# A change to a kernel

A Trainium2 kernel in raw Bass. Each change is traced through the code before it is run; then its result is given, and at the end why.

## The inputs

From the reference program:

~~~python
D_MODEL = 1024
BATCH = 1
SEQ = 256
DEPTH = 2
CHUNK = 64
N_MIXERS = 2
HEAD_SIZE = 64
N_HEADS = D_MODEL // HEAD_SIZE
D_FF = 4 * D_MODEL
CONV_WIDTH = 3
D_DECAY_LORA = 64
D_AAA_LORA = 64
D_MV_LORA = 32
D_GATE_LORA = 160
N_CONV_LAYERS = (DEPTH + 1) // 2
N_RWKV_LAYERS = DEPTH // 2
N_VRES = max(N_RWKV_LAYERS - 1, 0)
N_MOD = 6
NORM_EPS = 1e-6
GN_EPS = 64e-5
Q_BLOCK = 128
HEAD_DIM = 64
A_HEADS = D_MODEL // HEAD_DIM
A_KV_HEADS = 4
IDX_HEADS = 8
IDX_DIM = 64
TOPK_MAX = 256
B_HEADS = D_MODEL // HEAD_DIM
D_FF_2 = 4 * D_MODEL
ROPE_THETA = 10000.0
EPS = 1e-6
N_A = DEPTH // 2
N_B = DEPTH - N_A
A_Q = A_HEADS * HEAD_DIM
A_KV = A_KV_HEADS * HEAD_DIM
A_QI = IDX_HEADS * IDX_DIM
A_IN = A_Q + 2 * A_KV + A_QI + IDX_DIM + IDX_HEADS
A_SPLITS = [A_Q, A_Q + A_KV, A_Q + 2 * A_KV, A_Q + 2 * A_KV + A_QI, A_Q + 2 * A_KV + A_QI + IDX_DIM]
B_QK = B_HEADS * HEAD_DIM
B_KV_IN = 2 * B_QK + B_HEADS
_drawn_inputs = setup_inputs
def setup_inputs(seed=0):
    out = dict(first_inputs(seed))
    for name, value in second_inputs(seed + 1).items():
        if name != "x":
            out[name + "_2"] = value
    return out
def setup_inputs(seed=0):
    import zlib
    import numpy as np
    out = dict(_drawn_inputs(seed))
    spreads = {}
    factors = {'rw_w1': 6.603,
     'rw_w2': 5.769,
     'rw_a0': 2.797,
     'rw_a1': 3.127,
     'rw_a2': 2.884,
     'rw_ln_w': 2.964,
     'rw_ln_b': 4.306,
     'g_kv_2': 29.45,
     'g_attn_b_2': 28.976,
     'g_mlp_2': 4.816,
     'g_final_2': 30.468}
    for name, (base, spread) in spreads.items():
        noise = np.random.default_rng([zlib.crc32(name.encode()), seed]).standard_normal(out[name].shape)
        drawn = base * np.exp(spread * noise) if base else spread * noise
        out[name] = __import__('jax').numpy.asarray(drawn.astype(out[name].dtype))
    for name, factor in factors.items():
        out[name] = (out[name] * factor).astype(out[name].dtype)
    return out
~~~

## The kernel

This version passes the check below. Parts that the changes do not touch are left out, as marked.

~~~python
import itertools
from contextlib import ExitStack
import concourse.bass as bass
import numpy as np
from concourse import mybir
ALU = mybir.AluOpType
ACT = mybir.ActivationFunctionType
F32 = mybir.dt.float32
F32R = mybir.dt.float32r
AX_X = mybir.AxisListType.X
P = 128
SEQ = 256
D = 1024
KT = D // P
# ... lines 15 to 18 left out
HEADS = D // HD
# ... lines 20 to 23 left out
UC = 256
# ... lines 25 to 36 left out
VEC_C, VEC_FINAL, VEC_GA, VEC_GKV, VEC_GB, VEC_GMLP, VEC_GFIN = 256, 264, 272, 280, 288, 296, 312
N_VEC = 320
# ... lines 39 to 86 left out
def build(nc, A, out):
    with ExitStack() as ctx:
# ... lines 89 to 103 left out
        FM = [P, KT, SEQ]
# ... lines 105 to 108 left out
        w_hi = [new(f"w_hi{i}", [P, KT, UC], F32R) for i in range(2)]
        w_lo = [new(f"w_lo{i}", [P, KT, UC], F32R) for i in range(2)]
# ... lines 111 to 115 left out
        h_hi, h_lo = h_both[:, :, 0, :], h_both[:, :, 1, :]
        z_hi, z_lo = (at(n, FM, o, F32R) for n, o in zip(("z_hi", "z_lo"), act_off[2:]))
# ... lines 118 to 127 left out
        vecT = new("vecT", [P, N_VEC])
# ... lines 129 to 147 left out
        QUERY = (slice(0, P), slice(P, PACK))
# ... lines 149 to 250 left out
        un_pair = ctx.enter_context(nc.psum_tensor("un", [P, 2, 2, SEQ], F32))
        side_pair = ctx.enter_context(nc.psum_tensor("side", [P, 2, 2, SEQ], F32))
        un = [un_pair[:, i, :, :] for i in range(2)]
# ... lines 254 to 307 left out
        A_K, A_V, A_QI, A_KI = D, D + 256, D + 512, D + 1024
        KI_COLS = HD + IDX_HEADS
        U_KI = add([(0, KI_COLS, cols(w_in_a, A_KI, KI_COLS)[0][2]), (KI_COLS, P, cols(w_in_a, A_QI, P - KI_COLS)[0][2])])
# ... lines 311 to 319 left out
        U_F = add([(0, HEADS, cols(w_kv, 2 * D, HEADS)[0][2]), (HEADS, 32, cols(w_kv, 0, 32 - HEADS)[0][2])])
# ... lines 321 to 325 left out
        B_Q, B_K, B_V = (lambda j: 1 + j), (lambda j: 5 + 2 * j), (lambda j: 6 + 2 * j)
# ... lines 327 to 350 left out
        V_MLP = [13]
        V_RKV = V_MLP[0] + 16
        V_MLP.append(V_RKV + 12)
        V_A = V_MLP[1] + 16
        V_MLP.append(V_A + 9)
        V_B = V_MLP[2] + 16
        V_MLP.append(V_B + 13)
        Z_CONV, Z_MLP0, Z_RW, Z_MLP1, Z_A, Z_MLP2, Z_B, Z_MLP3 = 0, 4, 20, 24, 40, 44, 60, 64
        def zf_count(zc):
            return zc + 1 - UPD * sum(zc >= z for z in (Z_RW, Z_A, Z_B))
        Z_MLP = [Z_MLP0, Z_MLP1, Z_MLP2, Z_MLP3]
        N_CONV, N_MLP0, N_RW, N_MLP1, N_FIN1, N_A, N_MLP2, N_B, N_MLP3, N_OUT = range(10)
# ... lines 363 to 369 stand in the diff
        landed = [sem(f"unit_landed{i}") for i in range(NSTAGE)]
        hi_made, lo_made, unit_done, un_free = (sem(n) for n in ("hi_made", "lo_made", "unit_done", "un_free"))
        VEC_DMAS = 2
        def freed(v):
            return v + 1
        TURNED = (N_CONV, N_MLP0, N_RW, N_MLP1, N_A, N_MLP2, N_B, N_MLP3)
        def xs_of(n):
            return xs_rw if n == N_RW else xs_sq
        def sq_base(n):
            return 4 * (n if n < N_A else n - 1)
        def x_done(n):
            return 4 * (n if n < N_A else n - 1)
# ... lines 382 to 384 left out
        def sums_of(n):
            return N_FIN1 if n == N_A else n
        def x_piece(m, a, n):
            return m[:, a, HALF * n:HALF * (n + 1)]
        DEFERRED = (N_A, N_MLP2, N_B, N_MLP3)
# ... lines 390 to 430 left out
        def ada_sums(s):
            return un[0] if s in (1, LAST_SET) else misc
        def ada_turns(s):
            return un[0][:, 0, :] if s == LAST_SET else stat_ps[:, s % 2, :]
# ... lines 435 to 456 left out
        def pair_banks(b, p):
            return (acc[0], acc[1]) if p < (PAIRS_BESIDE if b else A_BESIDE) else (un[0], un[1])
        four_banks = (acc[3], acc[2], acc[3], un[0])
# ... lines 460 to 470 left out
        def _(sp):
            def load_unit(u):
                if u >= NSTAGE:
                    sp.wait_ge(lo_made, 2 * (u - NSTAGE + 1))
# ... lines 475 to 536 left out
        xs_low_made, xs_high_made, turned, first_done = (sem(n) for n in ("xs_low_made", "xs_high_made", "turned", "first_done"))
# ... lines 538 to 540 left out
        full_made, h_hi_made, h_lo_made = (sem(n) for n in ("full_made", "h_hi_made", "h_lo_made"))
# ... lines 542 to 565 left out
        def _(pool):
# ... lines 567 to 578 left out
            for m in range(KT):
                pool.wait_ge(mix_hi, m + 1)
                G.tensor_tensor(h_lo[:, m, :], mixf[:, m % 4, :], h_hi[:, m, :].bitcast(F32), ALU.subtract).then_inc(mix_lo, 1)
# ... lines 582 to 594 left out
            def build_ar(s):
                if s == 2:
                    pool.wait_ge(lo_made, 2 * (BESIDE_SLOT[1] + 1))
# ... lines 598 to 654 left out
            for r in range(N_ROPE):
                n = 1 if r == ROPE_KI else 2
                pool.wait_ge(un_free, freed(V_A + ROPE_USE[r]))
# ... lines 658 to 661 left out
                if r in (ROPE_K, ROPE_Q, ROPE_Q + 1):
                    u = U_QA + 1 + r - ROPE_K
                    pool.wait_ge(rope_done, r + 1)
                    pool.wait_ge(lo_made, 2 * u)
                    for s in range(2):
                        pool.wait_ge(hi_made, 2 * u + s + 1)
                        for kt in range(KT // 2 * s, KT // 2 * (s + 1)):
                            ins = G.tensor_tensor(w_lo[u % 2][:, kt, :], stage[u % NSTAGE][:, kt, :], w_hi[u % 2][:, kt, :].bitcast(F32), ALU.subtract)
                        ins.then_inc(lo_made, 1)
# ... lines 671 to 679 left out
        def _(act):
            A_ = nc.scalar.activation
            def split_half(u, s):
                if u >= NU:
                    return
                n = unit_cols(u)
                if s == 0:
                    act.wait_ge(landed[u % NSTAGE], 32 * (u // NSTAGE + 1))
                    if u >= 2:
                        act.wait_ge(unit_done, u - 1)
                half = W_HALF[s]
                if u == U_F:
                    A_(four_of(w_hi[u % 2], half), four_times(stage[u % NSTAGE], half), ACT.Copy).then_inc(hi_made, 1)
                    return
                A_(w_hi[u % 2][:, half, 0:n], stage[u % NSTAGE][:, half, 0:n], ACT.Copy).then_inc(hi_made, 1)
            def split(u):
                split_half(u, 0)
                split_half(u, 1)
# ... lines 698 to 751 left out
            def squares(n, k):
                square(sums_of(n), k)
                if n == N_A:
# ... lines 755 to 761 left out
                A_(ss_log, ss_all, ACT.Ln, bias=eps_norm, scale=1.0 / D).then_inc(log_done, QT)
                act.wait_ge(log_done, QT * n + QT)
                A_(root, ss_log, ACT.Exp, scale=-0.5).then_inc(root_ready, QT)
            def tiles_high(n, tiles, dst, gain_):
                for t in tiles:
# ... lines 767 to 774 stand in the diff
                    split_half(u + 4, 0)
                    tiles_high(n, range(4), h_hi, gain_)
                    split_half(u + 4, 1)
                    tiles_high(n, range(4, KT), h_hi, gain_)
                    split(u + 5)
                    return
                split(u + 2)
                split(u + 3)
                squares(n, 0)
# ... lines 784 to 789 stand in the diff
                squares(n, 3)
                if n == N_A:
# ... lines 792 to 800 stand in the diff
                    if between is not None and t in (1, 4):
                        split_half(between, t // 4)
                    act.wait_ge(turned, KT * TURNED.index(n) + t + 1)
                    g = gain_[:, t:t + 1]
                    if t % 2:
# ... lines 806 to 808 left out
                    A_(h_hi[:, t, :], tmp[:, t, :], ACT.Copy).then_inc(h_hi_made, 1)
                if later is not None:
# ... lines 811 to 815 left out
            def z_split(zc, j):
                act.wait_ge(zf_ready, zf_count(zc))
                A_(z_hi[:, 2 * j:2 * j + 2, :], zf[zc % 2][:], ACT.Copy).then_inc(z_hi_made, 1)
            def evac(u, v, dst, scale=1.0):
                act.wait_ge(unit_done, u + 1)
                A_(dst, un[v % 2][:], ACT.Copy, scale=scale).then_inc(un_free, 1)
            def mlp(m, n_next, gain_next=None):
                u, v, zc = U_MLP[m], V_MLP[m], Z_MLP[m]
                for g in range(GROUPS):
                    for j in range(UPD):
                        uu = u + 2 * UPD * g + j
                        if m == 0:
                            act.wait_ge(unit_done, uu + 1)
                            A_(relu_b[j % 2][:], un[(v + j) % 2][:], ACT.Relu).then_inc(relu_ready, 1)
                        else:
                            act.wait_ge(unit_done, uu + 1)
# ... lines 832 to 835 left out
                        else:
                            split_half(uu + 2, 0)
                            z_split(zc + UPD * g + j, j)
                            split_half(uu + 2, 1)
# ... lines 840 to 843 left out
                        if g == 0 and m >= 2:
# ... lines 845 to 848 left out
                            elif j == 2:
# ... lines 850 to 855 left out
                    elif n_next in DEFERRED:
# ... lines 857 to 859 left out
            def copy_set(i):
                if i is None:
# ... lines 862 to 872 left out
            A_(small[:, 8:16], vecT[:, VEC_C:VEC_C + KT], ACT.Exp, scale=-1.0).then_inc(silu_e, 1)
# ... lines 874 to 878 left out
            for j in range(12):
                if j < 8:
                    dst = (b_gate if j < 4 else tmp)[:, 2 * (j % 4):2 * (j % 4) + 2, :]
                    evac(U_CONV_IN + j, V_CONV + j, dst)
# ... lines 883 to 891 left out
            mix_dst = (h_hi, z_hi, h_hi)
# ... lines 893 to 919 left out
            def lora2_outs(half):
                for n in range(4):
# ... lines 922 to 924 left out
                    A_(rw_a[:, t, :], acc[n // 2][:, n % 2, :], ACT.Sigmoid, bias=vecT[:, VEC_A0 + t:VEC_A0 + t + 1]).then_inc(lora2_out, 1)
                    A_(rw_c[:, t, :], acc[2 + n // 2][:, n % 2, :], ACT.Sigmoid, bias=vecT[:, VEC_W0 + t:VEC_W0 + t + 1]).then_inc(lora2_out, 1)
# ... lines 927 to 937 left out
            for j in range(8):
                dst = (rw_k, rw_r)[j // 4]
# ... lines 940 to 974 left out
            def cross_operands(s, half):
                if half == 0:
                    act.wait_ge(built, s + 1)
                    if s == 0:
                        act.wait_ge(lo_made, 2 * (BESIDE_SLOT[1] + 1))
# ... lines 980 to 982 left out
            def value_evac(j, bank):
                act.wait_ge(unit_done, U_RWV + j + 1)
                act.wait_ge(sem("rw_ready"), 2)
                A_(rw_v[:, 2 * j:2 * j + 2, :], bank[:], ACT.Copy).then_inc(un_free, 1)
# ... lines 987 to 1000 left out
            def rw_split(j):
# ... lines 1002 to 1006 left out
                A_(z_hi[:, 2 * j:2 * j + 2, :], rw_k[:, 2 * j:2 * j + 2, :], ACT.Copy).then_inc(z_hi_made, 1)
# ... lines 1008 to 1026 left out
            for slot in range(SLOTS + 1):
                for n, (step, s, j, q) in enumerate(wkv_steps(slot)):
                    if step == "gram":
                        act.wait_ge(v_done, s + 1)
                        act.wait_ge(lo_made, 2 * (BESIDE_SLOT[0] + 1))
                        A_(v_tok[SLOT_SET[s]][:, q, :, :], half_bank(un[q], 1), ACT.Copy).then_inc(tok_out, 1)
# ... lines 1033 to 1035 left out
                    elif step == "t1":
                        act.wait_ge(t1_done, 10 * s + 2 * (j - 1) + q + 1)
                        A_(t1[:, q, :, :], half_bank(acc[q], 0), ACT.Copy).then_inc(t1_out, 1)
                        if j == 1:
                            act.wait_ge(tok_done, s + 1)
                            A_(bk_tok[SLOT_SET[s]][:, q, :, :, :].rearrange("p b c s -> p (b c s)"), flat(un[q]), ACT.Copy).then_inc(tok_out, 1)
# ... lines 1042 to 1091 left out
            def four_high(b, j):
                act.wait_ge(pv_done, b + 2 * j + 2)
                A_(z_hi[:, 2 * j:2 * j + 2, :], four_banks[j][:], ACT.Copy).then_inc(z_hi_made, 1)
            def rope_load(u, v, r, n, scale=1.0):
                act.wait_ge(unit_done, u + 1)
                if r >= 2:
                    act.wait_ge(rope_done, r - 1)
                A_(rope_in[r % 2][:, 0:n, :], un[v % 2][:, 0:n, :], ACT.Copy, scale=scale).then_inc(un_free, 1)
# ... lines 1100 to 1118 left out
            act.wait_ge(unit_done, U_VA + 1)
# ... lines 1120 to 1161 left out
            def value_out(m):
                j = (m - B_V(0)) // 2
                act.wait_ge(unit_done, U_F + m + 1)
                act.wait_ge(rms_ready, QT * N_B + QT)
                act.wait_ge(un_free, freed(V_B + m - 1))
# ... lines 1167 to 1202 left out
        def _(dve):
# ... lines 1204 to 1210 left out
            def split_half(u, s):
                if u >= NU:
                    return
                n = unit_cols(u)
                dve.wait_ge(hi_made, 2 * u + s + 1)
                half = W_HALF[s]
                if u == U_F:
                    V.tensor_tensor(four_of(w_lo[u % 2], half), four_times(stage[u % NSTAGE], half), four_of(w_hi[u % 2], half).bitcast(F32),
                                    ALU.subtract).then_inc(lo_made, 1)
                    return
                V.tensor_tensor(w_lo[u % 2][:, half, 0:n], stage[u % NSTAGE][:, half, 0:n], w_hi[u % 2][:, half, 0:n].bitcast(F32),
                                ALU.subtract).then_inc(lo_made, 1)
            def split(u):
                split_half(u, 0)
                split_half(u, 1)
# ... lines 1226 to 1251 left out
            def both_rms(n, dst):
# ... lines 1253 to 1258 left out
                V.scalar_tensor_tensor(out=dst, in0=root_sq, scalar=1.5, in1=root, op0=ALU.add, op1=ALU.mult).then_inc(rms_ready, QT)
                dve.wait_ge(rms_ready, QT * n + QT)
            def tiles_low(n, tiles, hi, lo, gain_):
                for t in tiles:
                    dve.wait_ge(h_hi_made, H_BASE[n] + h_lows(n, t, hi is z_hi))
                    V.scalar_tensor_tensor(out=lo[:, t, :], in0=raw_tile(t), scalar=gain_[:, t:t + 1], in1=hi[:, t, :].bitcast(F32),
                                           op0=ALU.mult, op1=ALU.subtract).then_inc(h_lo_made, 1)
            def norm_split(n, gain_, shift, later=None, between=None):
                base = H_BASE[n]
                def full(t):
                    dve.wait_ge(turned, KT * TURNED.index(n) + t + 1)
                    V.tensor_scalar(tmp[:, t, :], turned_tile(t), gain_[:, t:t + 1], shift[:, t:t + 1], ALU.mult, ALU.add).then_inc(full_made, 1)
                full(0)
                for t in range(KT):
                    if t % 2 and t + 1 < KT:
                        full(t + 1)
                    if between is not None and t == 2:
                        split_half(between, 0)
                    if t == 5:
                        split_half({N_CONV: 0, N_MLP0: U_MLP[0], N_MLP1: U_MLP[1]}[n], 1)
                    dve.wait_ge(h_hi_made, base + t + 1)
                    V.tensor_tensor(h_lo[:, t, :], tmp[:, t, :], h_hi[:, t, :].bitcast(F32), ALU.subtract).then_inc(h_lo_made, 1)
                if later is not None:
                    split(later)
            def z_split(zc, j):
                dve.wait_ge(z_hi_made, zc + 1)
                V.tensor_tensor(z_lo[:, 2 * j:2 * j + 2, :], zf[zc % 2][:], z_hi[:, 2 * j:2 * j + 2, :].bitcast(F32),
                                ALU.subtract).then_inc(z_lo_made, 1)
            def residual(n, k, row, weight=None):
                a, h = pieces(n)[k]
                y, old = flat(acc[2 * h + a]), x_piece(x, a, h)
                if weight is not None:
                    V.scalar_tensor_tensor(out=old, in0=y, scalar=weight[:, a:a + 1], in1=old, op0=ALU.mult, op1=ALU.add).then_inc(x_ready, 1)
                    return
                if row is not None:
# ... lines 1294 to 1298 left out
            def last_residuals(u, n, row, between=None, weight=None):
                if u != U_RWO:
                    split(u + 2)
                dve.wait_ge(unit_done, u + (3 if u == U_RWO else 2))
# ... lines 1303 to 1306 left out
                if between is not None:
                    between()
                if n in TURNED:
                    dve.wait_ge(first_done, LAST.index(u) + 1)
                    residual(n, 2, row, weight)
                    split_half(u + 4, 0)
                    dve.wait_ge(unit_done, u + 4)
                    residual(n, 3, row, weight)
                    if n == N_RW:
                        split_half(u + 4, 1)
# ... lines 1317 to 1321 left out
                for a in range(QT):
                    if a == 0:
                        dve.wait_ge(first_done, LAST.index(u) + 1)
                    else:
                        dve.wait_ge(unit_done, u + 4)
# ... lines 1327 to 1336 left out
            def input_piece(n, k, row, weight):
                s_ = sums_of(n)
                residual(s_, k, row, weight)
                if n == N_A:
# ... lines 1341 to 1345 left out
            def last_deferred(u, n, gain_, row=None, weight=None):
                if u in (U_OA, U_OB):
                    dve.wait_ge(unit_done, u + 3)
                    input_piece(n, 0, row, weight)
                    input_piece(n, 1, row, weight)
                    split_half(u + 4, 0)
                    dve.wait_ge(first_done, LAST.index(u) + 1)
                    input_piece(n, 2, row, weight)
                    tiles_low(n, range(2), h_hi, h_lo, gain_)
                    dve.wait_ge(unit_done, u + 4)
                    input_piece(n, 3, row, weight)
                    tiles_low(n, range(2, 4), h_hi, h_lo, gain_)
                    split_half(u + 4, 1)
                    tiles_low(n, range(4, KT), h_hi, h_lo, gain_)
                    split(u + 5)
                    return
                split(u + 2)
                dve.wait_ge(unit_done, u + 2)
                input_piece(n, 0, row, weight)
                input_piece(n, 1, row, weight)
# ... lines 1366 to 1390 stand in the diff
                    for j in range(UPD):
                        uu = u + 2 * UPD * g + j
                        k = zc + UPD * g + j
                        if m == 0:
                            dve.wait_ge(relu_ready, UPD * g + j + 1)
                            V.scalar_tensor_tensor(out=zf[k % 2][:], in0=un[(v + j) % 2][:], scalar=0.0, in1=relu_b[j % 2][:],
# ... lines 1397 to 1408 left out
                        else:
                            split_half(uu + 2, 0)
                            z_split(k, j)
                            split_half(uu + 2, 1)
# ... lines 1413 to 1434 left out
            V.tensor_copy(vecT[:], flat(un[0])[:, 0:N_VEC]).then_inc(un_free, 1)
# ... lines 1436 to 1438 left out
            V.tensor_tensor(c_silu, vecT[:, VEC_C:VEC_C + KT], small[:, 24:32], ALU.mult).then_inc(silu_ready, 1)
            dve.wait_ge(silu_ready, 1)
            V.tensor_copy(c_rep[:], c_silu.unsqueeze(2).to_broadcast([P, KT, 32])).then_inc(rep_ready, 1)
            def add_set(i):
                if i is None:
# ... lines 1444 to 1449 left out
                V.tensor_tensor(by_block(mods[s // 6][:, c0:c0 + 8]), turned_set, by_block(vecT[:, VEC_ADA_B + 8 * s:VEC_ADA_B + 8 * s + 8]),
# ... lines 1451 to 1468 left out
            def mod_gain(layer, sub):
                link(V.scalar_tensor_tensor(out=gain[:, 2 * layer + sub, :], in0=mods[layer][:, 24 * sub + 8:24 * sub + 16], scalar=1.0,
                                            in1=vecT[:, VEC_NORM_G + 8 * (2 * layer + sub):VEC_NORM_G + 8 * (2 * layer + sub) + 8],
# ... lines 1472 to 1479 left out
            conv_w = [vecT[:, VEC_CONV_W + 8 * k:VEC_CONV_W + 8 * k + 8] for k in range(3)]
            for j in range(12):
# ... lines 1482 to 1484 left out
                else:
                    k = j - 8
                    t0 = 2 * k
                    dve.wait_ge(unit_done, U_CONV_IN + j + 1)
                    dve.wait_ge(un_free, freed(V_CONV + 7))
                    V.tensor_tensor(u_pad[:, t0:t0 + 2, 2:PADT], un[(V_CONV + j) % 2][:], tmp[:, t0:t0 + 2, :], ALU.mult).then_inc(un_free, 1)
# ... lines 1491 to 1559 left out
            for j in range(8):
                if j == 4:
                    dve.wait_ge(unit_done, U_RWK + 4)
# ... lines 1563 to 1595 left out
            dve.wait_ge(lo_made, 2 * (BESIDE_SLOT[0] + 1))
            def beside_steps(slot, n):
# ... lines 1598 to 1603 left out
                if slot == 0 and n == 23:
                    dve.wait_ge(unit_done, U_RWV + 4)
# ... lines 1606 to 1609 left out
            def rw_split(j):
                dve.wait_ge(z_hi_made, Z_RW + j + 1)
                t = slice(2 * j, 2 * j + 2)
                V.tensor_tensor(z_lo[:, t, :], rw_k[:, t, :], z_hi[:, t, :].bitcast(F32), ALU.subtract).then_inc(z_lo_made, 1)
# ... lines 1614 to 1696 left out
            def rope(r, n, dst, bank=misc):
# ... lines 1698 to 1700 left out
                V.tensor_tensor(dst, dst, rope_c[:, 0:n, :], ALU.add).then_inc(rope_done, 1)
# ... lines 1702 to 1737 left out
            def scores(qt):
                dst = score[:, QUERY[qt]]
# ... lines 1740 to 1783 left out
            for p in range(PAIRS):
# ... lines 1785 to 1791 left out
                if p in (2, 4):
                    dve.wait_ge(lo_made, 2 * (U_QA + 4))
# ... lines 1794 to 1799 left out
            dve.wait_ge(unit_done, U_F + 1)
            dve.wait_ge(root_row_out, 1)
            V.tensor_tensor(f_z[:], un[V_B % 2][:, 0, :], root_row, ALU.mult).then_inc(un_free, 1)
            dve.wait_ge(un_free, freed(V_B))
# ... lines 1804 to 1813 left out
            def query_key_out(m):
                dve.wait_ge(unit_done, U_F + m + 1)
                dve.wait_ge(un_free, freed(V_B + m - 1))
# ... lines 1817 to 1848 left out
        def _(pe):
            MM = nc.tensor.matmul
            def three(out, hi_l, lo_l, hi_r, lo_r, start, stop):
                MM(out, hi_l, hi_r, start=start, stop=False, skip_group_check=True)
                MM(out, hi_l, lo_r, start=False, stop=False, skip_group_check=True)
                return MM(out, lo_l, hi_r, start=False, stop=stop, skip_group_check=True)
# ... lines 1855 to 1857 left out
            def unit(u, bank, xs, ready=None, tokens=False, first=True, last=True, kts=range(KT)):
                xh, xl = xs
                wh, wl = w_hi[u % 2], w_lo[u % 2]
                for kt in kts:
                    if kt % (KT // 2) == 0:
                        pe.wait_ge(lo_made, 2 * u + kt // (KT // 2) + 1)
                    if ready is not None:
                        ready(kt)
                    for m in range(2):
                        s = first and kt == 0 and m == 0
                        if tokens:
                            q = slice(P * m, P * m + P)
                            ins = three(bank[:, m, :], xh[:, kt, q], xl[:, kt, q], wh[:, kt, :], wl[:, kt, :], s, last and kt == KT - 1)
                        else:
                            c = slice(P * m, P * m + P)
                            ins = three(bank[:, m, :], wh[:, kt, c], wl[:, kt, c], xh[:, kt, :], xl[:, kt, :], s, last and kt == KT - 1)
                if kts[-1] == KT - 1:
                    ins.then_inc(unit_done, 1)
            def up_unit(u, pair, ready=None):
                wh, wl = w_hi[u % 2], w_lo[u % 2]
                for kt in range(KT):
                    if kt % (KT // 2) == 0:
                        pe.wait_ge(lo_made, 2 * u + kt // (KT // 2) + 1)
                    if ready is not None:
                        ready(kt)
                    for m in range(2):
                        c = slice(P * m, P * m + P)
                        MM(pair[:, m, :, :], wh[:, kt, c], h_both[:, kt, :, :], start=(kt == 0), stop=False, skip_group_check=True)
                    for m in range(2):
                        c = slice(P * m, P * m + P)
                        ins = MM(pair[:, m, 0, :], wl[:, kt, c], h_hi[:, kt, :], start=False, stop=(kt == KT - 1), skip_group_check=True)
                ins.then_inc(unit_done, 1)
            def wide_unit(u, j, ready=None, first=True, last=True, blocks=range(QT), rows=range(KT // 2)):
                h, k = j // 2, j % 2
                wh, wl = w_hi_wide[u % 2], w_lo_wide[u % 2]
                for a in blocks:
                    y, q = flat(acc[2 * h + a]), slice(P * a, P * a + P)
                    for i in rows:
                        kt = KT // 2 * k + i
                        if a == 0:
                            if i % 2 == 0:
                                pe.wait_ge(lo_made, 2 * u + i // 2 + 1)
                            if ready is not None:
                                ready(kt)
                        MM(y, z_hi[:, kt, q], wh[:, i, :], start=(first and kt == 0), stop=False, skip_group_check=True)
                        MM(y, z_hi[:, kt, q], wl[:, i, :], start=False, stop=False, skip_group_check=True)
                        ins = MM(y, z_lo[:, kt, q], wh[:, i, :], start=False, stop=(last and kt == KT - 1), skip_group_check=True)
                    if a == 0 and last and j == 3 and kt == KT - 1:
                        ins.then_inc(first_done, 1)
                if blocks[-1] == QT - 1 and rows[-1] == KT // 2 - 1:
                    ins.then_inc(unit_done, 1)
# ... lines 1909 to 1935 left out
            def unread(bank, n):
                for _ in range(n):
                    MM(flat(bank), ident, const[0][:, 0:2 * SEQ], start=True, stop=True)
            def keep_warm(v, n):
                free_bank(v)
                unread(un[v % 2], n)
            def turn_raw(n, tiles):
                half = 2 if tiles[0] == 0 else 4
                if n == N_A:
# ... lines 1945 to 1947 left out
                if tiles[0] == 0 and n == N_A:
                    pe.wait_ge(row_out, 4)
                for t in tiles:
                    for a in range(QT):
                        ins = nc.tensor.transpose(raw_tile(t)[:, P * a:P * a + P], (xs_sq if n == N_A else x)[:, a, P * t:P * t + P], ident)
# ... lines 1953 to 1956 left out
                ins.then_inc(root_row_done, 1)
            def last_units(u, ready, first=True, turn=None):
                for j in range(UPD):
                    if j == UPD - 1 and turn is not None:
                        turn_raw(turn, range(4))
# ... lines 1962 to 1973 stand in the diff
                        turn_next(n, kt)
                return ready
            def z_ready(zc):
                return lambda kt: pe.wait_ge(z_lo_made, zc + kt // 2 + 1) if kt % 2 == 0 else None
            def ada_products(k):
# ... lines 1979 to 2015 left out
            def mlp(m, n):
                u, v, zc = U_MLP[m], V_MLP[m], Z_MLP[m]
                for g in range(GROUPS):
                    for j in range(UPD):
                        ready = h_ready(n) if g == 0 and j == 0 else None
                        if m == 0:
                            free_bank(v + UPD * g + j)
                            unit(u + 2 * UPD * g + j, un[(v + j) % 2], (h_hi, h_lo), ready)
# ... lines 2024 to 2035 left out
                    if g == GROUPS - 1:
                        last_units(u + 2 * UPD * g + UPD, z_ready(zc + UPD * g), first=False, turn={1: N_A, 2: N_B}.get(m))
# ... lines 2038 to 2044 left out
            flat0 = flat(un[0])
# ... lines 2046 to 2053 left out
            unread(un[(V_CONV + 1) % 2], 5)
            for j in range(12):
                free_bank(V_CONV + j)
                unit(U_CONV_IN + j, un[(V_CONV + j) % 2], (h_hi, h_lo), h_ready(N_CONV) if j == 0 else None)
# ... lines 2058 to 2105 left out
            def mix_done(m0):
                def ready(kt):
                    if m0 == 0:
                        lora1_products(kt)
                    pe.wait_ge(mix_lo, m0 + kt + 1)
# ... lines 2111 to 2181 left out
            for slot in range(SLOTS + 1):
                for n, (step, s, j, q) in enumerate(wkv_steps(slot)):
# ... lines 2184 to 2233 left out
                    else:
# ... lines 2235 to 2255 left out
                        elif step == "u":
# ... lines 2257 to 2294 left out
            unread(un[V_MLP[1] % 2], 2)
# ... lines 2296 to 2302 left out
            HALVES = (range(KT // 2), range(KT // 2, KT))
# ... lines 2304 to 2319 left out
            def pair_values(b, p, v, z0):
# ... lines 2321 to 2325 left out
                bank = four_banks[p // 2][:, p % 2, :]
                for o, rows in enumerate(HEAD):
                    MM(bank[rows, 0:P], v(o, 0), pair_turned[:, o, 0, :], start=True, stop=True, skip_group_check=True)
                for o, rows in enumerate(HEAD):
                    MM(bank[rows, P:2 * P], v(o, 0), pair_turned[:, o, 1, :], start=True, stop=False, skip_group_check=True)
                for o, rows in enumerate(HEAD):
# ... lines 2332 to 2345 stand in the diff
                    pe.wait_ge(rope_done, ROPE_Q + k - 6)
                unit(U_KI + k, un[(V_A + k) % 2], h_tiles, tokens=tokens)
            def index_scores(qt):
                if qt == 0:
                    pe.wait_ge(ki_copied, 1)
# ... lines 2351 to 2358 left out
            def a_half(k, n, tokens=False):
                if n == 0:
                    free_bank(V_A + k)
                    if k >= 7:
                        pe.wait_ge(rope_done, ROPE_Q + k - 6)
                unit(U_KI + k, un[(V_A + k) % 2], h_tiles, tokens=tokens, kts=HALVES[n])
            def rot_query(j):
                v = V_A + 5 + j
                pe.wait_ge(un_free, freed(v))
                MM(un[v % 2][:], rot_w, rope_in[(ROPE_Q + j) % 2][:], start=True, stop=True).then_inc(rot_done, 1)
            def a_products(p):
                pe.wait_ge(rope_done, ROPE_Q + (N_ROPE - ROPE_Q if p >= A_BESIDE else p // 2 + 1))
# ... lines 2371 to 2377 stand in the diff
            for a in range(QT):
                nc.tensor.transpose(misc[:, 1, IDX_HEADS * a:IDX_HEADS * (a + 1)], rope_in[ROPE_KI % 2][HD:KI_COLS, 0, P * a:P * a + P],
                                    ident[HD:KI_COLS, HD:KI_COLS])
            rot(ROPE_KI, 1, V_A)
            a_unit(2)
            rot(ROPE_QI, 2, V_A + 1)
            a_half(3, 0)
            rot(ROPE_QI + 1, 2, V_A + 2)
            a_half(3, 1)
            index_scores(0)
            a_half(4, 0, tokens=True)
            rot(ROPE_K, 2, V_A + 3)
            index_scores(1)
            a_half(4, 1, tokens=True)
            a_unit(5)
            rot_query(0)
            a_unit(6)
# ... lines 2395 to 2397 left out
            a_half(7, 0)
            rot_query(1)
            a_products(1)
            a_half(7, 1)
            z_of = z_ready(Z_A)
            for p in range(1, PAIRS):
# ... lines 2404 to 2408 left out
                if p in (1, 2):
                    a_half(8, p - 1)
# ... lines 2411 to 2423 left out
            wide_unit(U_OA + 2, 1, z_of, rows=range(0, 2))
            a_values(PAIRS - 1)
            wide_unit(U_OA + 3, 3, rows=range(0, 2))
            wide_unit(U_OA + 2, 1, z_of, rows=range(2, 4))
            wide_unit(U_OA + 3, 3, rows=range(2, 4), blocks=range(0, 1))
# ... lines 2429 to 2442 stand in the diff
                tokens = m > UPD and (m - B_V(0)) % 2 == 0
                other = (lambda kt: pe.wait_ge(h_lo_made, H_BASE[N_B] + h_lows(N_B, kt, True))) if m == B_Q(0) else None
                unit(U_F + m, un[(V_B + m) % 2], (z_hi, z_lo) if m <= UPD else h_tiles, other, tokens=tokens, kts=kts)
            def forget_rows(n):
                for m in range(2):
# ... lines 2448 to 2451 left out
                        ins = MM(acc[g][:, m, :], ident[rows, head:head + 1].to_broadcast([HEADS, P]), f_neg[rows, :], start=True, stop=True)
                ins.then_inc(f_bcast, 1)
            def b_products(p):
                pe.wait_ge(un_free, freed(V_B + (B_K(p // 2) if p < PAIRS_BESIDE else B_V(UPD - 1))))
                pair_products(PAIRS, p, q_fm[:, p, :], kB_fm[:, p, :])
# ... lines 2457 to 2466 stand in the diff
            pe.wait_ge(f_ready, 1)
            for a in range(QT):
                ins = nc.tensor.transpose(misc[:, 0, HEADS * a:HEADS * (a + 1)], f_cum[0:HEADS, P * a:P * a + P], ident[0:HEADS, 0:HEADS])
            ins.then_inc(cumq_ready, 1)
            forget_rows(0)
            b_unit(B_Q(3))
            forget_rows(1)
            b_unit(B_K(0))
            b_unit(B_V(0))
            pe.wait_ge(cumk_ready, 8)
            for p in range(PAIRS_BESIDE):
                b_products(p)
                b_unit(B_BESIDE + p, HALVES[0])
                if p:
                    pair_turns(PAIRS, p - 1)
                b_unit(B_BESIDE + p, HALVES[1])
# ... lines 2483 to 2521 left out
~~~

## The check

Each version is built for the chip and then run in the instruction-level simulator with its race detector on. The run must end, and the outputs must be finite and agree with the reference within bounds. A version can fail by a data race, a semaphore race, a deadlock, NaN or inf, wrong values, a read of memory that it has not written, or a refusal by the build. The simulator fills memory that was never written with NaN and refuses most reads of bytes that still belong to an earlier tile.

## Change 1, to the kernel above

~~~diff
--- before.py
+++ after.py
@@ -363,7 +363,9 @@
         N_MLP = [N_MLP0, N_MLP1, N_MLP2, N_MLP3]
         H_BASE = {N_CONV: 0, N_MLP0: 8, N_MLP1: 16, N_A: 24, N_MLP2: 32, N_B: 40, N_MLP3: 56}
         def h_lows(n, t, other=False):
-            return t + 1 + (KT if other else 0)
+            if n == N_B:
+                return KT * (t // 4) + t % 4 + 1 + (4 if other else 0)
+            return t + 1
         ROPE_USE = (0, 1, 2, 3, 5, 6, 7, 8)
         ROPE_KI, ROPE_QI, ROPE_K, ROPE_Q, N_ROPE = 0, 1, 3, 4, 8
         const_in, const_b_in, x_loaded, vec_loaded, lora_loaded, bf_loaded = (sem(n) for n in ("const_in", "const_b_in", "x_loaded", "vec_loaded", "lora_loaded", "bf_loaded"))
@@ -767,8 +769,6 @@
                     act.wait_ge(turned, KT * TURNED.index(n) + (4 if t < 4 else 8))
                     if t >= 6:
                         act.wait_ge(h_lo_made, H_BASE[n] + h_lows(n, t - 2, dst is z_hi))
-                    elif dst is z_hi:
-                        act.wait_ge(h_lo_made, H_BASE[n] + KT)
                     A_(dst[:, t, :], raw_tile(t), ACT.Copy, scale=gain_[:, t:t + 1]).then_inc(h_hi_made, 1)
             def last_deferred(u, n, gain_):
                 if u in (U_OA, U_OB):
@@ -784,6 +784,9 @@
                 squares(n, 1)
                 split(u + 4)
                 tiles_high(n, range(4), h_hi, gain_)
+                if n == N_B:
+                    act.wait_ge(unit_done, u + 3)
+                    tiles_high(n, range(4), z_hi, vecT[:, VEC_GB:VEC_GB + KT])
                 squares(n, 2)
                 split(u + 5)
                 tiles_high(n, range(4, KT), h_hi, gain_)
@@ -792,9 +795,9 @@
                     both_roots(N_FIN1)
                     both_roots(N_A)
                 else:
-                    tiles_high(n, range(4), z_hi, vecT[:, VEC_GB:VEC_GB + KT])
+                    tiles_high(n, range(4, 6), z_hi, vecT[:, VEC_GB:VEC_GB + KT])
                     both_roots(n)
-                    tiles_high(n, range(4, KT), z_hi, vecT[:, VEC_GB:VEC_GB + KT])
+                    tiles_high(n, range(6, KT), z_hi, vecT[:, VEC_GB:VEC_GB + KT])
             def norm_split(n, gain_, shift, later=None, between=None):
                 base = H_BASE[n]
                 for t in range(KT):
@@ -1366,25 +1369,25 @@
                 split(u + 3)
                 split(u + 4)
                 tiles_low(n, range(4), h_hi, h_lo, gain_)
+                if n == N_B:
+                    tiles_low(n, range(4), z_hi, z_lo, vecT[:, VEC_GB:VEC_GB + KT])
                 dve.wait_ge(first_done, LAST.index(u) + 1)
                 input_piece(n, 2, row, weight)
                 dve.wait_ge(unit_done, u + 4)
                 input_piece(n, 3, row, weight)
+                split_half(u + 5, 0)
+                tiles_low(n, range(4, KT), h_hi, h_lo, gain_)
+                split_half(u + 5, 1)
                 if n == N_A:
-                    tiles_low(n, range(4, KT), h_hi, h_lo, gain_)
-                    split(u + 5)
                     both_rms(N_FIN1, rms_fin)
                     both_rms(N_A, rms)
                     V.tensor_tensor(rms_both, rms, rms_fin, ALU.mult).then_inc(both_ready, 1)
                     for a in range(QT):
                         V.tensor_scalar(x[:, a, :], xs_sq[:, a, :], rms_fin[:, a:a + 1], None, ALU.mult).then_inc(final_made, 1)
                 else:
-                    split_half(u + 5, 0)
-                    tiles_low(n, range(4, KT), h_hi, h_lo, gain_)
-                    split_half(u + 5, 1)
-                    tiles_low(n, range(4), z_hi, z_lo, vecT[:, VEC_GB:VEC_GB + KT])
+                    tiles_low(n, range(4, 6), z_hi, z_lo, vecT[:, VEC_GB:VEC_GB + KT])
                     both_rms(n, rms)
-                    tiles_low(n, range(4, KT), z_hi, z_lo, vecT[:, VEC_GB:VEC_GB + KT])
+                    tiles_low(n, range(6, KT), z_hi, z_lo, vecT[:, VEC_GB:VEC_GB + KT])
             def mlp(m, n_next, row, gain_next=None):
                 u, v, zc = U_MLP[m], V_MLP[m], Z_MLP[m]
                 for g in range(GROUPS):
@@ -1962,12 +1965,14 @@
                     wide_unit(u + j, j, ready if j < 2 else None, first=first)
                     if u == U_CONV_OUT:
                         ada_piece(S_OUT + j)
-            def h_ready(n):
+            def h_ready(n, beside=None):
                 base = H_BASE[n]
                 def ready(kt):
                     if n in DEFERRED:
                         if kt == (2 if n in N_MLP else 4):
                             turn_raw(n, range(4, KT))
+                            if beside is not None:
+                                beside()
                         pe.wait_ge(h_lo_made, base + h_lows(n, kt))
                     else:
                         pe.wait_ge(h_lo_made, base + kt + 1)
@@ -2332,14 +2337,6 @@
                     ins = MM(bank[rows, P:2 * P], v(o, 1), pair_turned[:, o, 2, :], start=False, stop=True, skip_group_check=True)
                 ins.then_inc(pv_done, 1)
             h_tiles = (h_hi, h_lo)
-            pe.wait_ge(lo_made, 2 * U_KI + 2)
-            wh, wl = w_hi[U_KI % 2], w_lo[U_KI % 2]
-            bank = un[V_A % 2]
-            index_ready = h_ready(N_A)
-            for kt in range(KT):
-                index_ready(kt)
-                ins = three(bank[:, 0, :], wh[:, kt, 0:P], wl[:, kt, 0:P], h_hi[:, kt, :], h_lo[:, kt, :], kt == 0, kt == KT - 1)
-            ins.then_inc(unit_done, 1)
             def a_unit(k, tokens=False):
                 free_bank(V_A + k)
                 if k >= 7:
@@ -2371,7 +2368,15 @@
                 pair_products(0, p, q_fm[:, p, :], k_dup[:, p // 2, :])
             def a_values(p):
                 pair_values(0, p, lambda o, a: vA_tok[:, a, HD * (p // 2):HD * (p // 2 + 1)], Z_A)
-            a_unit(1)
+            pe.wait_ge(lo_made, 2 * U_KI + 2)
+            wh, wl = w_hi[U_KI % 2], w_lo[U_KI % 2]
+            bank = un[V_A % 2]
+            index_ready = h_ready(N_A, lambda: a_half(1, 0))
+            for kt in range(KT):
+                index_ready(kt)
+                ins = three(bank[:, 0, :], wh[:, kt, 0:P], wl[:, kt, 0:P], h_hi[:, kt, :], h_lo[:, kt, :], kt == 0, kt == KT - 1)
+            ins.then_inc(unit_done, 1)
+            a_half(1, 1)
             pe.wait_ge(both_ready, 1)
             root_to_row(rms_both)
             pe.wait_ge(un_free, freed(V_A))
@@ -2429,14 +2434,6 @@
             turn_raw(N_MLP2, range(4))
             wide_unit(U_OA + 3, 3, rows=range(2, 4), blocks=range(1, 2))
             mlp(2, N_MLP2)
-            forget_ready = h_ready(N_B)
-            pe.wait_ge(lo_made, 2 * U_F + 2)
-            wh, wl = w_hi[U_F % 2], w_lo[U_F % 2]
-            for kt in range(KT):
-                forget_ready(kt)
-                ins = three(un[V_B % 2][:, 0, :], wh[:, kt, 0:P], wl[:, kt, 0:P], h_hi[:, kt, :], h_lo[:, kt, :],
-                            kt == 0, kt == KT - 1)
-            ins.then_inc(unit_done, 1)
             def b_unit(m, kts=range(KT)):
                 if kts[0] == 0:
                     free_bank(V_B + m)
@@ -2457,10 +2454,18 @@
             def b_values(p):
                 pe.wait_ge(un_free, freed(V_B + B_V(p // 2)))
                 pair_values(PAIRS, p, lambda o, a: vB_tok[:, a, HD * (2 * p + o):HD * (2 * p + o + 1)], Z_B)
-            b_unit(B_Q(0), HALVES[0])
+            forget_ready = h_ready(N_B, lambda: b_unit(B_Q(0), HALVES[0]))
+            pe.wait_ge(lo_made, 2 * U_F + 2)
+            wh, wl = w_hi[U_F % 2], w_lo[U_F % 2]
+            for kt in range(KT):
+                forget_ready(kt)
+                ins = three(un[V_B % 2][:, 0, :], wh[:, kt, 0:P], wl[:, kt, 0:P], h_hi[:, kt, :], h_lo[:, kt, :],
+                            kt == 0, kt == KT - 1)
+            ins.then_inc(unit_done, 1)
+            b_unit(B_Q(0), range(4, 6))
             pe.wait_ge(rms_ready, QT * N_B + QT)
             root_to_row(rms)
-            b_unit(B_Q(0), HALVES[1])
+            b_unit(B_Q(0), range(6, KT))
             b_unit(B_Q(1))
             b_unit(B_Q(2))
             pe.wait_ge(root_row_out, 1)
~~~

### Trace

Step 1, the diff by hunk.
- `h_lows`: new numbering of `h_lo_made`/`h_hi_made` for N_B only, `KT * (t // 4) + t % 4 + 1 + (4 if other else 0)`; other norms get `t + 1`.
- `tiles_high`: the z branch waiting `H_BASE[n] + KT` is dropped.
- ACT `last_deferred`: z tiles 0-3 move ahead of `squares(n, 2)` behind `unit_done, u + 3`; the tail becomes z 4-5, roots, z 6-7.
- DVE `last_deferred`: z 0-3 lows move ahead of `input_piece(n, 2...)`; unit u+5's split wraps h 4-7 for N_A too; z 4-5, rms, z 6-7.
- PE `h_ready`: a callback `beside` after `turn_raw(n, range(4, KT))`.
- PE, N_A: the KI loop moves below `a_half`; unit U_KI+1 runs as `a_half(1, 0)` inside it and `a_half(1, 1)` after it.
- PE, N_B: the U_F loop moves below `b_unit`; B_Q(0) runs as kts 0-3 inside, 4-5 after, 6-7 after `root_to_row(rms)`.

Step 2, numbering against issue order for N_B. `H_BASE[N_B]` is 40. ACT issues h 0-3 (41-44), z 0-3 (45-48), h 4-7 (49-52), z 4-5 (53, 54), z 6-7 (55, 56). DVE issues lows in the same order. The formula gives h0 = 1, z0 = 5, z3 = 8, h4 = 9, h7 = 12, z4 = 13, z7 = 16, so 41, 45, 48, 49, 52, 53, 56. All agree, and N_MLP3 starts at 56. N_A (24) and N_MLP2 (32) use eight each with t+1. B_Q(0) passes `True` in `h_lows(N_B, kt, True)`, so it waits on z.

Step 3, throttle waits at t >= 6. h6 waits `h_lows(n, 4)` = 49, h7 waits 50: DVE produces them after h_hi 49 and 50, already issued. z6 waits 53, z7 waits 54: DVE makes them before `both_rms`. Does the rms link form a cycle? ACT issues z 4-5, then `both_roots(n)`, then z6; DVE does z 4-5 lows, then waits for the roots, then z6. Neither roots nor lows 53-54 need z6, so no cycle.

Step 4, are z tiles 0-3 overwritten while PE still reads them? `wide_unit` uses `kt = KT // 2 * k + i` with k = j % 2: j=0 and j=2 read kt 0-3, j=1 and j=3 read kt 4-7. The last reader of z 0-3 is unit u+2, and `act.wait_ge(unit_done, u + 3)` means units through u+2 have completed. `z_lo` is written by DVE after `h_hi_made` 45-48, which ACT increments after that wait, so it is covered as well. Tiles 4-5 are read by u+3: ACT's `split(u + 5)` waits `unit_done, u - 1` evaluated at u+5, that is u+4, before them. Both overwrites are ordered.

Step 5, can the new ACT wait stall? PE's unit u+2 needs `lo_made` for u+2, done by DVE's `split(u + 2)` earlier. In fact ACT's `split(u + 4)` already waited unit_done u+3. The extra wait adds no edge.

Step 6, the removed `H_BASE[n] + KT` wait. What could it have protected? The z reads come from `raw_tile(t)`, which stays as `turned` left it. For z 0-3, h lows 0-3 may still be reading the same raw tiles on DVE. Both are reads; the PSUM page warns of read-read collisions between engines in a bank, which would be a serious objection if it were new. Within the retained code ACT's h1 to h3 already run beside DVE's h0 low without a wait, over eight 1 KiB tiles, so some overlap already exists; the layout of `raw_tile` is left out and stays unsettled. For writes to z_hi, step 4 supplies the order. PE's writes into raw 4-7 follow x pieces 2 and 3, which DVE now makes after z lows 0-3, so raw 0-3's z reads are finished before those transposes as far as data dependence goes; the exact wait in `turn_raw` is left out.

Step 7, KI loop on PE. kt 0-3 wait 25-28. At kt = 4, `n in N_MLP` is false for N_A, so the trigger is 4: turn_raw, then `a_half(1, 0)`. It waits `lo_made` 2(U_KI+1)+1. With U_KI = u+4, that is DVE's `split_half(u + 5, 0)`, now placed before `tiles_low(n, range(4, KT)...)`; in the earlier order the half came after h 4-7, which would not hang either, since those lows need only the transposes. ACT's split of u+5 needs `unit_done` u+4, the last down unit, complete. Then kt 4-7 wait 29-32. `a_half(1, 1)` waits the second half, made after h 4-7 lows. No dependence on KI completing.

Step 8, does `free_bank(V_A + 1)` wait for KI's own evacuation? The definition is left out. The later explicit `pe.wait_ge(un_free, freed(V_A))`, after unit 1, and the two alternating banks indicate it waits for the use two back. Bank parity: V_MLP[1] = 41, V_A = 57, so KI is in un[1] and unit 1 in un[0]; V_B = 82, forget in un[0], B_Q(0) in un[1]. Interleaved groups lie in different banks, so one group's `start` does not clear the other's bits, which the Trainium skill's PSUM page states per bank and quadrant.

Step 9, could raw tiles lie in the un bank written early? The before version wrote un[1] from B_Q(0) once z_lo 0 was ready while raw tiles were still to be read, and un[0] from U_F's kt = 0 likewise. `raw_tile` takes only t, so neither un bank holds raw data that the earlier a_half could destroy.

Step 10, `unit_done` order. `unit` increments only when `kts[-1] == KT - 1`. `HALVES[0]` ends at 3 and range(4, 6) at 5: no increment. KI and U_F increment after kt 7, before unit 1's or B_Q(0)'s final half. Counts keep their meaning. For range(4, 6), kt = 4 takes the `lo_made` wait for the second half; range(6, KT) needs none. `start` is only at kt = 0, stop at kt = 7.

Step 11, weights. U_KI+1's slot has the parity of u+3, complete when ACT rewrites it and when DVE does (`unit_done, u + 4`). The next rewrite of KI's slot, unit U_KI+2, waits `unit_done` U_KI+1, that is KI done. The same holds around U_F.

Step 12, U_F loop. After kt 3 (44), turn_raw waits for x pieces 2 and 3, and B_Q(0) kts 0-3 wait 45-48 and `lo_made` for u+5's first half, issued by DVE before h 4-7. kt 4-7 then wait 49-52, B_Q 53-54, rms, B_Q 55-56. DVE reaches each without PE beyond the transposes. `root_to_row(rms)` follows z 0-5 lows, a superset of what it followed before, so whatever it writes is no earlier relative to raw reads. `forget_rows` into acc comes after B_Q(0), whose waits cover all z lows.

Step 13, names. `HALVES` and `h_ready` are defined above; `a_half` and `b_unit` are defined before their loops run. `vecT[:, VEC_GB:...]` was loaded at the start.

Step 14, weighing. No fault was found on the printed lines. The riskiest new access is the early write of z_hi 0-3 during unit u+3, closed by `act.wait_ge(unit_done, u + 3)` and the tile split of `wide_unit`. Residual doubt lies in the hidden `turn_raw`, `raw_tile` and `free_bank`, and in any unseen wait on the old N_B numbering. The forecast is that the version passes.

Verdict before the run: it passes the check (chance of passing: 86 in 100).

### Result

The version failed with a data race.

~~~text
PsumBankConflict: PSUM bank conflict (core 0): DVE READ(acc0) and the earlier Activation READ(acc0) both use PSUM bank 0, partitions 0-31, and nothing orders them: the earlier instruction is Activation instruction #852 and engine DVE is only synchronized with Activation instructions through #848.
Prior Instruction I-2640 : ACT Activation wait:S[turned]>=52 out=[dt.float32r@z_hi_59_set:[[2048, 128], [1, 256]]] in=[dt.float32@acc0_set:[[512, 128], [1, 256]], 0, dt.float32@vecT_66_set+288:[[320, 128], [1, 1]], 0] func=ActivationFunctionType.Copy  update:S[h_hi_made]++1
Current Instruction I-5391 : DVE TensorScalarPtr wait:S[h_hi_made]>=41 out=[dt.float32r@h_both_58_set+256:[[4096, 128], [1, 256]]] in=[dt.float32@acc0_set:[[512, 128], [1, 256]], dt.float32@vecT_66_set+280:[[320, 128], [1, 1]], dt.float32@h_both_58_set:[[4096, 128], [1, 256]]] op0=AluOpType.mult reverse0=False op1=AluOpType.subtract reverse1=False apply_transpose=False is_tensor_scalar_addr=False is_scalar_tensor_tensor=True is_tensor_tensor_scan=False negate_second_output=False  update:S[h_lo_made]++1
~~~

## Trying a fix

DVE's h low 0 waits only for `h_hi_made` 41 and reads acc0; ACT's z high 0, waiting for `turned` 52, reads it too. DVE is synchronized through Activation #848, and the z read is #852: h 0 and z 0 stand four highs apart. Step 6 weighed this pairing, then took ACT's h 1 to h 3 beside that low as the same overlap; those are likely in other banks. The trigger is the removal of the `H_BASE[n] + KT` wait. Z 4 and 5 lost it too, and can meet the h 4 to 7 lows. A repair can order each early z read after the h lows of its group of four: 44 for z 0-3, 52 for z 4-5. `tiles_high` serves both calls, and the moves stay.

~~~diff
--- before.py
+++ after.py
@@ -770,4 +770,6 @@
                     if t >= 6:
                         act.wait_ge(h_lo_made, H_BASE[n] + h_lows(n, t - 2, dst is z_hi))
+                    elif dst is z_hi:
+                        act.wait_ge(h_lo_made, H_BASE[n] + h_lows(n, 3 if t < 4 else KT - 1))
                     A_(dst[:, t, :], raw_tile(t), ACT.Copy, scale=gain_[:, t:t + 1]).then_inc(h_hi_made, 1)
             def last_deferred(u, n, gain_):
~~~

The waits become 44 and 52, so DVE has finished the h reads of a group before ACT reads it for z. Z 6 and 7 keep 53 and 54, which lie behind all h lows. DVE needs only h highs already issued to reach 44 or 52, so no cycle arises. The z lows beside later z highs match the passing version. A hidden bank conflict around the moved PE units remains the main risk. Chance of passing: 86 in 100.

The patched version passed the check.

The run confirms that the two waits remove the reported conflict with no deadlock; the version was not run on a chip. They cure it with more order than the same tile needs: z 0 waits for 44, its own tile's low is 41. Some overlap is given up, the moves stay. That z 4 and 5 can meet the h 4 to 7 lows is too wide: h 6 and h 7 wait for 49 and 50 earlier in ACT's order, so the h lows of tiles 4 and 5 are done before z 4. The wait of 52 adds order only against h lows 6 and 7, which matters only if they share a bank with tile 4 or 5. It was not tested alone, and the definition of `raw_tile`, which would settle that layout, is left out. The forecast's "DVE needs only h highs already issued" is false: 52 also needs z highs 45-48, the splits, `first_done` and `unit_done`.

## Why change 1 failed

The deciding rule is in the Trainium skill's PSUM page: two engines may not access one bank and quadrant at the same time, reads against reads included. Before the change, `act.wait_ge(h_lo_made, H_BASE[n] + KT)` held z 0 to z 5 until all eight h lows, 48 in the old numbering, were done. The page measured a ScalarE read with a VectorE read raising `PSUM_COLLISION` with wrong data, so such an overlap does harm on a chip.

The trace in hindsight. Step 6 went wrong. It asked what the removed wait protected, recalled the read-read collision, then set it aside because "ACT's h1 to h3 already run beside DVE's h0 low without a wait". Those are different tiles, and that they share a bank was never shown. Z 0 against h low 0 needs no layout, since both call `raw_tile(0)`. Each h low waits for its own tile's high, so the two h reads of one tile are ordered; the z reads of tiles 0 to 3 had no wait on their h lows.

Step 14 named the `z_hi` write as riskiest and closed it with `unit_done`, which orders PE's reads and not DVE's. Step 3 checked t >= 6 for a cycle but did not ask what orders z 4 and z 5, which have no such wait of their own, against h lows 6 and 7.

The numbering in step 2 holds, and the patched version's waits are counted from it.

To carry over. When a semaphore wait is removed between ScalarE and VectorE reads of PSUM, check same-bank pairs even if both only read: for each read that was moved or lost its wait, find what orders it against every read by the other engine in the same bank and quadrant. The read of the same tile is the pair that can be checked without knowing the layout.
